# A change to a kernel

A Trainium2 kernel in raw Bass. Each change is traced through the code before it is run; then its result is given, and at the end why.

## The inputs

From the reference program:

~~~python
D_MODEL = 1024
BATCH = 1
SEQ = 256
DEPTH = 1
CHUNK = 64
N_MIXERS = 3
PLE_DIM = 256
D_FF = 4 * D_MODEL
NORM_EPS = 1e-6
SSM_GROUP = 16
SSM_GROUPS = D_MODEL // SSM_GROUP
SSM_STATE = 64
DT_MIN = 1e-3
DT_MAX = 1e-1
CONV_WIDTH = 3
FOX_HEAD_DIM = 64
FOX_HEADS = D_MODEL // FOX_HEAD_DIM
Q_BLOCK = 128
N_SSM_LAYERS = len(range(0, DEPTH, N_MIXERS))
N_CONV_LAYERS = len(range(1, DEPTH, N_MIXERS))
N_FOX_LAYERS = len(range(2, DEPTH, N_MIXERS))
DEPTH_2 = 2
GRID_W = 64
CTX_LEN = 256
HEAD_DIM = 64
BRANCH_WIDTH = D_MODEL // 2
FOURIER_GROUP_DIM = 64
FOURIER_GROUPS = BRANCH_WIDTH // FOURIER_GROUP_DIM
CONV_WIDTH_2 = BRANCH_WIDTH
CONV_KERNEL = 31
GQA_Q_HEADS = BRANCH_WIDTH // HEAD_DIM
GQA_GROUP = 4
GQA_KV_HEADS = GQA_Q_HEADS // GQA_GROUP
DIFF_QK_DIM = HEAD_DIM
DIFF_V_DIM = 2 * HEAD_DIM
DIFF_HEADS = BRANCH_WIDTH // DIFF_V_DIM
N_BRANCH = 4
FFN_HIDDEN = -(-8 * D_MODEL // (3 * 256)) * 256
ROPE_BASE = 10000.0
AXIS_ROT_DIM = HEAD_DIM // 2
EPS = 1e-6
def setup_inputs(seed=0):
    out = dict(first_inputs(seed))
    for name, value in second_inputs(seed + 1).items():
        if name != "x":
            out[name + "_2"] = value
    return out
def setup_inputs(seed=0):
    import zlib
    import numpy as np
    out = dict(_drawn_inputs(seed))
    spreads = {}
    factors = {'norm_ple': 8.0,
     'ssm_lam_re': 8.0,
     'ssm_lam_im': 2.874,
     'ssm_log_dt': 2.889,
     'ssm_b_re': 3.976,
     'ssm_b_im': 3.963,
     'ssm_c_re': 4.088,
     'ssm_c_im': 3.996,
     'norm_mix_2': 8.0,
     'conv_b_2': 8.0,
     'conv_ln_g_2': 8.0,
     'conv_ln_b_2': 8.0,
     'q_norm_2': 8.0,
     'k_norm_2': 8.0,
     'lam_q1_2': 4.267,
     'lam_k1_2': 3.067,
     'lam_q2_2': 3.862,
     'lam_k2_2': 5.504,
     'diff_norm_2': 8.0,
     'norm_ffn_2': 6.947,
     'final_norm_2': 2.908}
    for name, (base, spread) in spreads.items():
        noise = np.random.default_rng([zlib.crc32(name.encode()), seed]).standard_normal(out[name].shape)
        drawn = base * np.exp(spread * noise) if base else spread * noise
        out[name] = __import__('jax').numpy.asarray(drawn.astype(out[name].dtype))
    for name, factor in factors.items():
        out[name] = (out[name] * factor).astype(out[name].dtype)
    return out
~~~

## The kernel

This version passes the check below. Parts that the changes do not touch are left out, as marked.

~~~python
from contextlib import ExitStack
import numpy as np
import concourse.bass as bass
from concourse import mybir
F32 = mybir.dt.float32
F32R = mybir.dt.float32r
I32 = mybir.dt.int32
ALU = mybir.AluOpType
ACT = mybir.ActivationFunctionType
AX_X = mybir.AxisListType.X
P = 128
D = 1024
KD = D // P
SEQ = 256
# ... lines 15 to 18 left out
GROUPS, GH, STATE = 64, 16, 64
CH = 8
NCH = SEQ // CH
PAIRS = GROUPS // 2
LAYERS = 2
BW = 512
TAPS = 31
# ... lines 26 to 31 left out
C_ID, C_DFT, C_DIM, C_ROPE, C_EYE, C_SEL, C_END = 0, 128, 640, 896, 1024, 1040, 1072
C_REP, C_CHK, C_ALL = 1072, 1200, 1216
REP, CHK = 128, 256
RING = 4
SLOT = 2048
# ... lines 37 to 62 left out
    def add(self, ins):
        ins.then_inc(self.sem, 1)
        self.n += 1
        return ins
    def value(self):
        return self.n
    def wait(self):
        self.eng.wait_ge(self.sem, self.value())
# ... lines 71 to 75 left out
def build(nc, A, out, spill):
    ctx = ExitStack()
    with ctx:
        base = [nc.sbuf_base]
        def at(name, shape, dt=F32, offset=None):
            off = base[0] if offset is None else offset
            off = (off + 31) // 32 * 32
            t = nc.alloc_sbuf_tensor_at(name, shape, dt, offset=off)
            size = 4
            for s in shape[1:]:
                size *= s
            if offset is None:
                base[0] = off + size
            return t, off, off + size
        def sb(name, shape, dt=F32):
            return at(name, shape, dt)[0]
        def sem(name):
            return ctx.enter_context(nc.semaphore(name))
        const = sb("const", [P, C_END])
# ... lines 95 to 106 left out
        wh = sb("wh", [P, 2, SLOT], F32R)
        wl = sb("wl", [P, 2, SLOT], F32R)
# ... lines 109 to 111 left out
        gb = ctx.enter_context(nc.psum_tensor("gb", [P, 4, 512], F32))
        mb = ctx.enter_context(nc.psum_tensor("mb", [P, 4, 512], F32))
# ... lines 114 to 128 left out
        F = part_b("F", [P, 2, 8, 2, CH, GH])
# ... lines 130 to 133 left out
        F2 = at("F2", [P, 8, 2, CH, GH], F32, offset=arena0 + 32768)[0]
        gl = at("gl", [P, KD, 512], F32, offset=arena0)[0][:, :, 256:512].rearrange("p (s k) t -> p s k t", s=2)
        part_c = area(arena0 + 32768 + 8192, arena0 + 32768 + 16384)
        aP = part_c("aP", [P, CH + 1, 2, PAIRS])
        sq = part_c("sq", [P, D])
        tE = sq
        ss = part_c("ss", [P, 4, 2])
        chk = part_c("chk", [P, 2, GH])
        fac = part_c("fac", [P, NCH])
        sine = part_c("sine", [P, 1])
        part_w = area(arena0 + 32768 + 16384, arena0 + 65536)
        Bb = part_w("Bb", [P, 2, PAIRS, GH])
        Ct = part_w("Ct", [P, 2, PAIRS, 2 * GH])
        pw = part_w("pw", [P, CH + 1, 2, PAIRS])
        aS = part_w("aS", [P, 2, 2, PAIRS])
        part_d = area(arena1, end)
# ... lines 150 to 156 stand in the diff
        cnat = at("cnat", [P, 2, 4, P], F32, offset=toep_at + 8192)[0]
        u_at = part_d.mark[0]
        U = part_d("U", [P, GROUPS, NCH])
        gain = at("gain", [P, PAIRS, GH], F32, offset=u_at)[0]
        s_at = part_d.mark[0]
# ... lines 162 to 169 stand in the diff
        adat = part_d("adat", [P, 256])
        part_m = area(arena1, end)
        th = part_m("th", [P, 2, 512])
# ... lines 173 to 248 left out
        s_small = sem("selectors_loaded")
# ... lines 250 to 255 left out
        s_Db = sem("skip_gain_loaded")
        s_Bn = sem("b_and_mixer_gain_loaded")
        s_lt = sem("lambda_transposed")
        s_vt = sem("vectors_transposed")
        s_ct5 = sem("c_transposed")
        s_vc = sem("vectors_copied")
        s_Ctc = sem("c_copied")
        s_lc = sem("lambda_copied")
        s_th = sem("silu_tanh_ready")
        s_chk = sem("rstd_by_chunk_ready")
        s_fp5 = sem("factors_multiplied")
        s_fac = sem("factors_copied")
# ... lines 268 to 273 left out
        s_at = sem("ada_group_selected")
        hi_ready = sem("weights_hi_ready")
        w_ready = sem("weights_lo_ready")
# ... lines 277 to 279 left out
        s_dve = sem("dve_step")
# ... lines 281 to 287 left out
        s_F = sem("F_ready")
# ... lines 289 to 291 left out
        s_E = sem("E_ready")
        s_ss = sem("squares_summed")
        s_U = sem("U_transposed")
        s_Uc = sem("U_copied")
        s_Vc = sem("V_copied")
        s_sk = sem("skip_ready")
        s_S = sem("states_ready")
        s_K = sem("K_multiplied")
# ... lines 300 to 330 left out
        s_x1 = sem("residual_added")
# ... lines 332 to 404 left out
        p_glu = phase("glu", 8, 4, lambda it, j: cols(glu, it * 512 + (j // 2) * 256 + (0 if j % 2 else D)),
# ... lines 406 to 456 left out
        m0 = u0 = 0
        for p in phases:
            p.m0, p.u0, p.g = m0, u0, []
# ... lines 460 to 468 stand in the diff
        p_glu.g += [EARLY_ADA + i for i in range(EARLY_GLU)]
        ada_after, ada_tail = {}, {}
        ada_g = [n if n < EARLY_ADA else n + EARLY_GLU for n in range(FIRST_ADA)]
        def ring_ada():
            ada_g.append(len(RINGSEQ))
# ... lines 474 to 480 stand in the diff
                p.g.append(len(RINGSEQ))
                RINGSEQ.append(("w", p, i))
                if i == 1 and previous in ada_tail:
                    ada_tail[previous].append(ring_ada())
                if (p.name, i) in INLINE:
# ... lines 486 to 502 left out
        def raw_half(p, it, j, h):
            kt, n = half_shape(p, j)
            r = rawv(p.g[it * p.body + j] % RING, p.kts[j], p.cols)
            return r[:, :, h * P:h * P + P] if p.cols == 256 else r[:, h * kt:(h + 1) * kt, :]
        def split_half(t, p, j, h):
            kt, n = half_shape(p, j)
# ... lines 509 to 515 stand in the diff
        def load(sp, g):
            if g == 0:
                sp.wait_ge(s_U, 1)
            if g >= RING:
                last = RINGSEQ[g - RING]
                if last[0] == "ada":
                    sp.wait_ge(ada_used, last[1] + 1)
                else:
                    sp.wait_ge(w_ready, 2 * (last[1].m0 + last[2] + 1))
            now = RINGSEQ[g]
            if now[0] == "ada":
                l, b = divmod(now[1], ADA)
                sp.dma_start(rawv(g % RING, KD), cols(wada[l], b * 256)).then_inc(landed[g % RING], 16)
            else:
                p, (it, j) = now[1], divmod(now[2], now[1].body)
                if in_two(g):
                    for e, src in enumerate(p.halves(it, j)):
                        sp.dma_start(rawv(g % RING, p.kts[j], p.cols)[64 * e:64 * e + 64], src)\
                            .then_inc(landed[g % RING], 16)
                    return
                sp.dma_start(rawv(g % RING, p.kts[j], p.cols), p.src(it, j)).then_inc(landed[g % RING], 16)
        def toep_dma(sp):
            sp.wait_ge(s_Kc, 2)
            for j in range(CH - 1):
                low = GH * (CH - 1 - j)
                sp.dma_start(toep[low:P, j, :, :], toep[0:P - low, CH - 1, :, :]).then_inc(s_T, 16)
# ... lines 542 to 552 left out
        def ada_block(pe, n):
            i, (n0, n1) = next((i, g) for i, g in enumerate(GROUPS_ADA) if g[0] <= n < g[1])
            ring_landed(pe, ada_g[n])
            if n == n0 and i == 3:
                pe.wait_ge(s_mod, 2)
            W, b, o = rawv(ada_g[n] % RING, KD), n - n0, ada_acc[i]
            for k in range(KD):
                c = 32 * (k % 4)
                ins = nc.tensor.matmul(o[c:c + 32, :], sc[:, k, 30 - 2 * b:62 - 2 * b], W[:, k, :],
                                       start=(b == 0 and k < 4), stop=(n == n1 - 1 and k >= 4))
            ins.then_inc(ada_used, 1)
# ... lines 564 to 581 left out
        def _(sp):
            sp.dma_start(const[:, 0:C_DFT], A["consts"][:, 0:C_DFT]).then_inc(s_const, 16)
# ... lines 584 to 592 left out
            sp.dma_start(lnat[:, 0, :], A["ssm_lam_re"][0].rearrange("(q g) p -> q (g p)", g=2)).then_inc(s_lnat, 16)
            sp.wait_ge(s_lnat, 16 * 3)
            xc = A["x"][0].rearrange("(c j) d -> j c d", j=CH)
            for ri, name in enumerate(("ssm_b_re", "ssm_b_im")):
                bn = A[name][0].rearrange("(q g) p h -> (g p) q h", g=2)
                for r in range(2):
                    sp.dma_start(Bn[:, ri, 16 * r:16 * r + 16, :], bn[:, 16 * r:16 * r + 16, :]).then_inc(s_Bn, 16)
            rowg = A["norm_mix"][0].rearrange("(q g h) -> g q h", g=2, h=GH)
            for g in range(2):
                sp.dma_start(gain[64 * g:64 * g + 64, :, :], rowg[g].partition_broadcast(64)).then_inc(s_Bn, 16)
            for j in range(CH):
                sp.dma_start(h32[:, CH - 1 - j, :], xc[j]).then_inc(s_h32[j // 2], 16)
            sp.dma_start(xnat[:, :, :], A["x"][0].rearrange("(a p) d -> p a d", p=P)).then_inc(s_xnat, 16)
            c_im = A["ssm_c_im"][0].rearrange("(r q g) h p -> r g q h p", r=4, g=2)
# ... lines 607 to 613 stand in the diff
            for r, n, k in vec:
                sp.dma_start(vnat[r:r + k, 0, :], rows(n)).then_inc(s_vnat, 16)
                nd += 1
            for l in range(LAYERS):
                sp.dma_start(vnat[0:TAPS * 4, 1 + l, :],
                             A["conv_w_2"][l].rearrange("k (t p) -> (k t) p", p=P)).then_inc(s_vnat, 16)
                nd += 1
            r = 0
            for n, k in vec3:
                sp.dma_start(vnat[r:r + k, 3, :], rows(n)).then_inc(s_vnat, 16)
# ... lines 624 to 636 stand in the diff
                if g == TOEP_AT:
                    toep_dma(sp)
                for l in range(LAYERS):
                    here = x[:, :, 0:layer_T(l)]
                    if g == L2[l]["zf"].g[1]:
                        sp.wait_ge(s_xf, l + 1)
                        sp.dma_start(spill[:, :, 0:layer_T(l)], here).then_inc(s_xs, 16)
                    if g == L2[l]["b", 3].g[6]:
                        sp.wait_ge(s_xs, 16 * (l + 1))
                        sp.wait_ge(s_ott, l + 1)
                        sp.dma_start(here, spill[:, :, 0:layer_T(l)]).then_inc(s_xd, 16)
# ... lines 648 to 650 left out
            sp.wait_ge(s_out, 16 * 4)
# ... lines 652 to 689 left out
        def gemm_act(act, p, evac, before=None, tail=None, split_first=True):
            def turn(it):
                for j in range(p.body):
# ... lines 693 to 696 left out
                    late = tail is not None and i >= p.n - 2
# ... lines 698 to 786 left out
        def norm_pe(pe, n, ring, dg, late=None):
# ... lines 788 to 821 left out
            def step(ins):
                T1.add(ins)
                T1.wait()
# ... lines 825 to 838 left out
            def step(ins):
                T1.add(ins)
                T1.wait()
# ... lines 842 to 902 left out
        def squares(T1, ring, f, nf, ts, more=None):
# ... lines 904 to 909 left out
            dst = ring[:, a, ts] if f < 2 else ring[:, f % 2:f % 2 + nf, ts]
# ... lines 911 to 924 left out
        def operand_act(act, n, ring, shift=None):
            _, T, _ = NORMS[n]
            for k in range(KD):
# ... lines 928 to 930 left out
                else:
                    for i, part in enumerate(parts(T)):
                        dst = xh[:, k, home(n, T) if T == SEQ else part]
# ... lines 934 to 1188 left out
        def heads_act(act, l, name, nt, more=None, ahead_of=None):
            p = L2[l][name]
            def evac(it, j):
                multiplied(act, p, it, j)
                src = tview(p, j, nt)
                if name == "gq":
                    dst = gq[:, 0:nt, :].rearrange("p t (i e d) -> p t i e d", i=4, e=2)[:, :, :, j, :]
                    src = src.rearrange("p t (i d) -> p t i d", i=4)
                else:
                    buf = {"zf": zf, "gkv": gkv, "dq": dq, "dk": dk, "dv": dv}[name]
                    dst = buf[:, 0:nt, j * 256:(j + 1) * 256]
# ... lines 1200 to 1219 left out
        def heads_pe(pe, l, name, nt, between=None):
            p = L2[l][name]
            for j in range(p.n):
# ... lines 1223 to 1228 left out
                H = wh[:, m % 2, :].rearrange("p (h k n) -> p k h n", h=2, k=KD)
                L = wl[:, m % 2, :].rearrange("p (h k n) -> p k h n", h=2, k=KD)
# ... lines 1231 to 1327 left out
        def final_transposes(it, j):
            p = L2[LAYERS - 1]["f2", 1]
            i = 4 * it + j
            for k in ([i - 1] if i else []) + ([KD - 1] if i == KD - 1 else []):
                wait_drained(nc.tensor, p, k // 4, k % 4, 1)
                for a in range(2):
                    dst = gb[:, 1, a * P:a * P + P] if k == KD - 1 else mb[:, 2 * a + k // 4, (k % 4) * P:(k % 4) * P + P]
# ... lines 1335 to 1342 left out
        def branch4(pe, l, b, before=None):
# ... lines 1344 to 1407 left out
        def ffn2_pe(pe, p, T, pairs, after=None):
            def turn(it):
                for j in range(p.body):
# ... lines 1411 to 1413 left out
                    for k in range(kt):
# ... lines 1415 to 1417 left out
                        if kk == 0:
                            pe.wait_ge(w_ready, it * (2 * p.body) + (2 * m + h + 1))
                            H, L = split_half(wh, p, j, h), split_half(wl, p, j, h)
                        XH, XL = fhh[:, k, home("layer", T)], fhl[:, k, home("layer", T)]
# ... lines 1422 to 1571 left out
            def step(ins):
                D1.add(ins)
                D1.wait()
# ... lines 1575 to 1599 left out
        def layer_dve(dve, D1, l):
# ... lines 1601 to 1606 left out
            def step(ins):
                D1.add(ins)
                D1.wait()
# ... lines 1610 to 1688 left out
            def tap_steps():
                for k in range(TAPS):
                    for f in range(4):
# ... lines 1692 to 1697 left out
                        else:
# ... lines 1699 to 1701 left out
                            src, dst = m if k > FROM_PSUM else a, m if FROM_PSUM <= k < TAPS - 1 else a
# ... lines 1703 to 1707 left out
            FROM_PSUM = (TAPS_FIRST + TAPS_ZF + TAPS_EARLY + TAPS_DFT + 3 * TAPS_0) // 4
# ... lines 1709 to 1717 left out
            def zf_sums(j):
                p = q["zf"]
                late = tview(p, j, nt)[:, 1:nt:2]
# ... lines 1721 to 1760 left out
            def branch_dve(b, between=None):
                p = q["b", b]
                for it in range(2):
                    for j in range(0, 4, 2):
# ... lines 1765 to 1771 left out
                        dst = mix[:, 2 * pair:2 * pair + 2, 0:T]
# ... lines 1773 to 1909 left out
        def _(act):
            A1 = Tally(act, s_act)
            act.dma_start(lnat[:, 3, 0:2], A["ssm_log_dt"][0].rearrange("(q g) -> q g", g=2)).then_inc(s_lnat, 16)
            act.dma_start(lnat[:, 1, :], A["ssm_lam_im"][0].rearrange("(q g) p -> q (g p)", g=2)).then_inc(s_lnat, 16)
# ... lines 1914 to 1916 left out
            nc.scalar.copy(sm[:, 0:3, :], mb[:, 1, 0:96].rearrange("p (a q) -> p a q", a=3)).then_inc(s_lc, 1)
# ... lines 1918 to 1920 left out
            act.sem_inc(s_dt, 1)
# ... lines 1922 to 1929 left out
            act.sem_inc(s_sin, 1)
# ... lines 1931 to 1942 left out
            act.sem_inc(s_ss, 1)
            act.wait_ge(s_xt, 1)
# ... lines 1945 to 1964 stand in the diff
            act.wait_ge(s_vz, 2)
            A1.add(nc.scalar.activation(sc[:, :, 30:31], vecs[:, V_C:V_C + 8].rearrange("p (k o) -> p k o", o=1),
# ... lines 1967 to 1970 left out
            act.sem_inc(s_th, 1)
            def v_copy(r):
# ... lines 1973 to 1980 stand in the diff
                    act.wait_ge(s_w1u, q - 3)
                nc.scalar.copy(w1[:, q % 4, :, :], gb[:, 1 + q % 2, 0:256].rearrange("p (r m) -> p r m", r=2))\
# ... lines 1983 to 1990 left out
            act.wait_ge(s_K, 1)
            lags = toep[:, CH - 1, :, :].rearrange("p (q b) h -> p b q h", b=2)
            for b in range(2):
                nc.scalar.copy(lags[:, b, :, :], mb[:, b, :].rearrange("p (q h) -> p q h", h=GH)).then_inc(s_Kc, 1)
            for j in range(EARLY_GLU):
                if j == 1:
                    act.wait_ge(s_E, 4)
# ... lines 1998 to 2056 left out
        def _(pool):
# ... lines 2058 to 2060 left out
            nc.gpsimd.memset(Ct[:, :, :, GH:], 0.0).then_inc(s_vz, 1)
            nc.gpsimd.memset(zeros[:, :, :], 0.0).then_inc(s_vz, 1)
            pool.wait_ge(s_lnat, 16 * 3)
            c_re = A["ssm_c_re"][0].rearrange("(r q g) h p -> r g q h p", r=4, g=2)
            for r in range(4):
                for g in range(2):
                    pool.dma_start(cnat[:, 0, r, 64 * g:64 * g + 64], c_re[r, g]).then_inc(s_cnat, 16)
            pool.dma_start(Db, A["ssm_d"][0].rearrange("(k g h) -> k g h", k=4, h=GH)
# ... lines 2069 to 2074 stand in the diff
                P1.wait()
            g_ = nc.gpsimd
            pool.wait_ge(s_pw, 1)
            pstep(g_.tensor_copy(aP[:, 1, :, :], pw[:, CH, :, :]))
            for n, lo in ((1, 2), (2, 3), (4, 5)):
# ... lines 2080 to 2082 left out
                dr, di = (aP[:, lo:lo + n, ri, :] for ri in range(2))
                tmp = sm[:, 20:20 + n, :]
                P1.add(g_.tensor_tensor(dr, ar, br, ALU.mult))
                pstep(g_.tensor_tensor(tmp, ai, bi, ALU.mult))
                P1.add(g_.tensor_tensor(dr, dr, tmp, ALU.subtract))
# ... lines 2088 to 2094 stand in the diff
                pj = [pw[:, 1:CH + 1, k, q].rearrange("p j q -> p q j").unsqueeze(3).to_broadcast(shape) for k in range(2)]
                lw = [Ct[:, k, q, 0:GH].unsqueeze(2).to_broadcast(shape) for k in range(2)]
                tmp = tE[:, :].rearrange("p (q j h) -> p q j h", q=8, h=GH)
                dst = E[:, 8 * r:8 * r + 8, ri, :, :]
                P1.add(g_.tensor_tensor(dst, pj[0], lw[ri], ALU.mult))
                pstep(g_.tensor_tensor(tmp, pj[1], lw[1 - ri], ALU.mult))
                pstep(g_.tensor_tensor(dst, dst, tmp, (ALU.add, ALU.subtract)[ri]))
            pool.wait_ge(s_Ctc, 2)
            pool.wait_ge(s_Bb, 1)
            pool.wait_ge(s_U, 1)
            e_half(0, 0)
            pool.wait_ge(s_th, 1)
            for s_ in range(2):
                o = V_C + 8 * s_
                pstep(g_.tensor_scalar(sc[:, :, 30 + s_], sc[:, :, 30 + s_], 0.5, 0.5, ALU.mult, ALU.add))
                pstep(g_.tensor_tensor(sc[:, :, 30 + s_], sc[:, :, 30 + s_], vecs[:, o:o + 8], ALU.mult))
# ... lines 2111 to 2120 stand in the diff
                    for f in range(0, KD // 2, 2):
                        if f == 0:
                            pool.wait_ge(s_cxt, 2)
                            pool.wait_ge(s_cxc, 1)
                        xs = x[:, f:f + 2, SEQ:SEQ + CTX]
                        P1.wait()
# ... lines 2127 to 2131 left out
                    P1.wait()
                    pool.sem_inc(s_cq, 1)
                def turn(it, p=p):
                    for j in range(p.body):
# ... lines 2136 to 2138 left out
                        if p is p_glu and it == 0 and j == EARLY_GLU:
                            pool.wait_ge(w_ready, 2 * EARLY_GLU)
# ... lines 2141 to 2146 left out
                        for h in range(2):
                            pool.wait_ge(hi_ready, it * (2 * p.body) + (2 * m + h + 1))
                            nc.gpsimd.tensor_tensor(split_half(wl, p, j, h), raw_half(p, it, j, h),
                                                    split_half(wh, p, j, h).bitcast(F32), ALU.subtract)\
                                .then_inc(w_ready, 1)
# ... lines 2152 to 2154 left out
        def gemm_pe(pe, p, T, X, need=None, after=None, lead=()):
            def products(o, H, L, k, XH, XL, st, sp_):
                nc.tensor.matmul(o, H[:, k, :], XH, start=st, stop=False)
                nc.tensor.matmul(o, H[:, k, :], XL, start=False, stop=False)
                return nc.tensor.matmul(o, L[:, k, :], XH, start=False, stop=sp_)
            def leading():
# ... lines 2161 to 2164 left out
                for k in range(kt):
                    need(0, 0, k)
                    XH, XL = X(0, k)
# ... lines 2168 to 2173 left out
            def turn(it):
                for j in range(p.body):
# ... lines 2176 to 2183 left out
                    for b in range(2):
                        if it == 0 and (j, b) in lead:
                            continue
                        pe.wait_ge(w_ready, it * (2 * p.body) + (2 * m + b + 1))
                        H, L = split_half(wh, p, j, b), split_half(wl, p, j, b)
                        for k in range(kt):
                            if need is not None and b == 0:
                                need(it, j, k)
                            XH, XL = X(j, kb * kt + k)
# ... lines 2193 to 2205 left out
        def _(pe):
# ... lines 2207 to 2211 left out
            pe.wait_ge(s_ldt, 1)
            nc.tensor.transpose(mb[:, 1, 64:96], lnat[:, 2, :], ident[0:PAIRS, 0:PAIRS]).then_inc(s_lt, 1)
            def warm(n, bank):
# ... lines 2215 to 2221 stand in the diff
                    ins = nc.tensor.transpose(gb[:, k // 2, (k % 2) * 256 + a * P:(k % 2) * 256 + a * P + P],
# ... lines 2223 to 2245 stand in the diff
                ins = nc.tensor.transpose(gb[:, 1, a * P:a * P + P], vnat[:, a, :], ident)
            ins.then_inc(s_vt, 1)
            warm(2, 2)
            pe.wait_ge(s_vc, 1)
            def w1_transposes(q):
                if q % 8 == 0:
                    pe.wait_ge(s_F, q // 8 + 1)
# ... lines 2253 to 2269 left out
            pe.wait_ge(s_Uc, 1)
            for q in range(PAIRS + 1):
                if q < PAIRS:
# ... lines 2273 to 2282 stand in the diff
                for blk in range(4):
                    for ri in range(2):
                        for c in range(4):
                            q = 16 * i + 4 * blk + c
                            for b, rows in enumerate(halves):
# ... lines 2288 to 2292 left out
            def k_back(i):
# ... lines 2294 to 2300 left out
                                               start=False, stop=(i == 1 and blk == 3))
                if i == 1:
                    ins.then_inc(s_K, 1)
# ... lines 2304 to 2319 stand in the diff
            pe.wait_ge(s_Kc, 2)
            pe.wait_ge(s_Vc, 4)
            def y_products(d):
                if d >= 2:
                    pe.wait_ge(s_yv, d - 1)
                if d % 2 == 0:
                    pe.wait_ge(s_E, d // 2 + 1)
# ... lines 2327 to 2331 left out
                for ri in range(2):
                    for c in range(4):
                        q = 4 * d + c
                        for b, rows in enumerate(halves):
                            ins = nc.tensor.matmul(o[c][b], S[rows, :, ri, q], E[rows, q, ri, :, :],
                                                   start=False, stop=(ri == 1))
# ... lines 2338 to 2345 stand in the diff
                        pe.wait_ge(s_xl, 8 * n + k + 1)
                return need
            def selection(group, at):
                return lambda i: ada_select(pe, group) if i == at else None
# ... lines 2350 to 2398 left out
        def _(dve):
            D1 = Tally(dve, s_dve)
            v = nc.vector
            def step(ins):
                D1.add(ins)
                D1.wait()
# ... lines 2405 to 2445 left out
            dve.sem_inc(s_pw, 1)
# ... lines 2447 to 2461 left out
            cf = [sm[:, k, :].unsqueeze(2).to_broadcast([P, PAIRS, GH]) for k in (15, 17)]
            cmul(Bb[:, 0, :, :], Bb[:, 1, :, :], Bn[:, 0, :, :], Bn[:, 1, :, :], cf[0], cf[1],
                 tE[:, 0:PAIRS * GH].rearrange("p (q h) -> p q h", h=GH))
# ... lines 2465 to 2470 stand in the diff
            for a in range(2):
# ... lines 2472 to 2536 stand in the diff
            Vg = V[:, :, :, :].rearrange("p (g i) r q -> p g i r q", i=8)
            def advance(nxt, cur, add, i, n):
                t = tS[:, 0:n, :, :]
                ar = aP[:, (1, CH)[i], 0, :].unsqueeze(1).unsqueeze(1).to_broadcast([P, n, 2, PAIRS])
# ... lines 2541 to 2565 left out
            dve.wait_ge(s_E, 3)
# ... lines 2567 to 2569 left out
            L = [Sg[:, 1:G4, 1:8, ri, :] for ri in range(2)]
            t0, t1 = (a[:, 0:(G4 - 1) * 7 * PAIRS].rearrange("p (g n q) -> p g n q", g=G4 - 1, q=PAIRS)
                      for a in (w1[:, :, :, :].rearrange("p a r m -> p (a r m)"), tE))
            for ri, op in ((0, ALU.subtract), (1, ALU.add)):
                D1.add(v.tensor_tensor(t0, pa[0], c0[ri], ALU.mult))
                step(v.tensor_tensor(t1, pa[1], c0[1 - ri], ALU.mult))
# ... lines 2576 to 2587 stand in the diff
                            mb[:, 2 * (d % 2):2 * (d % 2) + 2, 0:P].rearrange("p a (j h) -> p j a h", j=CH))\
                    .then_inc(s_yv, 1)
# ... lines 2590 to 2597 left out
            def gelu_lo(d):
                dve.wait_ge(s_xh, d + 1)
                v.scalar_tensor_tensor(xl[:, d, home("glu", SEQ)], gl[:, d % 2, 3, :], 0.5,
                                       xh[:, d, home("glu", SEQ)].bitcast(F32),
                                       ALU.mult, ALU.subtract).then_inc(s_xl, 1)
            for d in range(KD + 1):
# ... lines 2604 to 2606 left out
                    gelu_gate(d - 1)
                if d < KD:
# ... lines 2609 to 2614 stand in the diff
                    for j in range(0, p.body, 2):
                        s = (j // 2) % 2
# ... lines 2617 to 2630 left out
                dve.sem_inc(s_res, 1)
# ... lines 2632 to 2691 left out
def kernel(**inputs):
# ... lines 2693 to 2695 left out
    arrays, A = {}, {}
    for name in _INS + ["consts"]:
        a = np.ascontiguousarray(shape_constants() if name == "consts" else inputs[name])
        arrays[f"in_{name}"] = a
        A[name] = nc.dram_tensor(f"in_{name}", a.shape, mybir.dt.from_np(a.dtype), kind="ExternalInput").ap()
# ... lines 2701 to 2705 left out
~~~

## The check

Each version is built for the chip and then run in the instruction-level simulator with its race detector on. The run must end, and the outputs must be finite and agree with the reference within bounds. A version can fail by a data race, a semaphore race, a deadlock, NaN or inf, wrong values, a read of memory that it has not written, or a refusal by the build. The simulator fills memory that was never written with NaN and refuses most reads of bytes that still belong to an earlier tile. The race detector takes semaphore waits and drains, with what follows from them, as order. Queue order serves between TensorE's matmuls and transposes, except in the row-tile case below; on another engine it does not order a compute instruction's write after an earlier compute instruction's read, whatever the distance. It also counts as data races, when nothing orders them, two engines on one PSUM bank and 32-partition quadrant, reads included; two matmuls from different row tiles of one tiling mode into one bank and quadrant; and two Pool instructions in which different Q7 cores both read or both write the same 16 partitions, the cores being counted from each operand's start partition. A wait on an engine's compute instruction covers its earlier compute instructions. Most reads of SBUF or PSUM bytes last written under another tensor's name are refused, padding included.

## Change 1, to the kernel above

~~~diff
--- before.py
+++ after.py
@@ -150,7 +150,8 @@
         E = part_d("E", [P, PAIRS, 2, CH, GH])
         toep_at = part_d.mark[0]
         toep = part_d("toep", [P, CH, GROUPS, GH])
-        Fg = [F[:, 0], F[:, 1], F2, E[:, 24:32]]
+        F3 = x[:, :, SEQ:SEQ + 256].rearrange("p q (r j h) -> p q r j h", r=2, j=CH)
+        Fg = [F[:, 0], F[:, 1], F2, F3]
         h32 = at("h32", [NCH, CH, D], F32, offset=arena1)[0]
         xg = at("xg", [NCH, GROUPS, CH, GH], F32, offset=raw_at)[0]
         xnat = at("xnat", [P, 2, D], F32, offset=toep_at)[0]
@@ -162,8 +163,8 @@
         S = part_d("S", [P, NCH, 2, PAIRS])
         Bn = at("Bn", [P, 2, PAIRS, GH], F32, offset=s_at)[0]
         zeros = at("zeros", [P, GROUPS, GH], F32, offset=s_at + 4096)[0]
-        Db = x[0:GH, 0:4, SEQ:SEQ + 256].rearrange("p k (g h) -> p k g h", h=GH)
-        Dg = x[0:GH, 4:8, SEQ:SEQ + 256].rearrange("p k (g h) -> p k g h", h=GH)
+        Db = at("Db", [P, 4, GH, GH], F32, offset=s_at + 8192)[0][0:GH]
+        Dg = at("Dg", [P, 4, GH, GH], F32, offset=u_at + 2048)[0][0:GH]
         KT = at("KT", [P, 4, 2, 256], F32, offset=arena0)[0]
         part_d.mark[0] = (end - 3008) // 32 * 32
         sc = part_d("sc", [P, KD, 62])
@@ -460,9 +461,9 @@
             m0 += p.n
             u0 += p.n // p.units
         ADA = 24
-        GROUPS_ADA = ((0, 12), (12, 24), (24, 40), (40, 48))
+        GROUPS_ADA = ((0, 14), (14, 24), (24, 40), (40, 48))
         FIRST_ADA = GROUPS_ADA[0][1]
-        EARLY_ADA, EARLY_GLU = 5, 2
+        EARLY_ADA, EARLY_GLU = 10, 2
         RINGSEQ = [("ada", n) for n in range(EARLY_ADA)]
         RINGSEQ += [("w", p_glu, i) for i in range(EARLY_GLU)]
         RINGSEQ += [("ada", n) for n in range(EARLY_ADA, FIRST_ADA)]
@@ -474,7 +475,7 @@
             RINGSEQ.append(("ada", len(ada_g) - 1))
             return len(ada_g) - 1
         INLINE = [(name, i) for name, n in (("mlp1", 16), ("mlp2", 16)) for i in range(1, n, 2)]
-        INLINE += [(name, i) for name in ("mlp1", "mlp2") for i in (2, 6, 10, 14)]
+        INLINE += [("mlp1", 2), ("mlp1", 6), ("mlp1", 10), ("mlp1", 14), ("mlp2", 2), ("mlp2", 8)]
         previous = None
         for p in phases:
             for i in range(len(p.g), p.n):
@@ -509,7 +510,8 @@
             o = h * (SLOT // 2)
             return t[:, (p.m0 + j) % 2, o:o + kt * n].rearrange("p (k n) -> p k n", k=kt)
         NVEC = 5 + 2 + 9
-        TOEP_AT = 7
+        TOEP_AT = 12
+        BEFORE_ZEROS = 4
         TABLES_AT = 40
         def layer_T(l):
             return SEQ + CTX if l == 0 else SEQ
@@ -607,7 +609,7 @@
             for r in range(4):
                 for g in range(2):
                     sp.dma_start(cnat[:, 1, r, 64 * g:64 * g + 64], c_im[r, g]).then_inc(s_gn, 16)
-            sp.dma_start(const[:, C_EYE:C_END], A["consts"][:, C_EYE:C_END]).then_inc(s_small, 16)
+            sp.dma_start(const[:, C_SEL:C_END], A["consts"][:, C_SEL:C_END]).then_inc(s_small, 16)
             sp.dma_start(const[:, REP:CHK + GH], A["consts"][:, C_REP:C_ALL]).then_inc(s_small, 16)
             sp.wait_ge(s_vz, 1)
             nd = 0
@@ -624,13 +626,15 @@
                 r += k
                 nd += 1
             assert nd == NVEC
+            for g in range(BEFORE_ZEROS):
+                load(sp, g)
             sp.wait_ge(s_vz, 4)
             sp.wait_ge(s_ss, 1)
             sp.wait_ge(s_ct5, 1)
             for j in range(CH - 1):
                 low = GH * (CH - 1 - j)
                 sp.dma_start(toep[0:low, j, :, :], zeros[0:low, :, :]).then_inc(s_T0, 16)
-            for g in range(len(RINGSEQ)):
+            for g in range(BEFORE_ZEROS, len(RINGSEQ)):
                 if g == TABLES_AT:
                     sp.wait_ge(s_fp5, 1)
                     sp.dma_start(const[:, C_DFT:C_EYE], A["consts"][:, C_DFT:C_EYE]).then_inc(s_tab, 16)
@@ -1945,20 +1949,17 @@
             nc.scalar.copy(x[:, :, 0:SEQ], gb[:, :, :].rearrange("p b (k t) -> p (b k) t", k=2)).then_inc(s_x1, 1)
             def f_row_zero(r):
                 act.wait_ge(s_Bb, 1)
-                if r == 3:
-                    act.wait_ge(s_U, 1)
                 if r == 2:
                     act.wait_ge(s_vt, 1)
                 for ri in range(2):
                     nc.scalar.copy(Fg[r][:, :, ri, 0, :], Bb[:, ri, 8 * r:8 * r + 8, :]).then_inc(s_F0, 1)
+            act.wait_ge(s_fp5, 1)
+            nc.scalar.copy(fac[:, :], gb[:, 3, 0:NCH]).then_inc(s_fac, 1)
+            f_row_zero(0)
             act.wait_ge(s_ct5, 1)
             act.wait_ge(s_vz, 3)
             nc.scalar.copy(Ct[:, 0, :, 0:GH], gb[:, 1, :].rearrange("p (q h) -> p q h", h=GH)).then_inc(s_Ctc, 1)
             nc.scalar.mul(Ct[:, 1, :, 0:GH], gb[:, 2, :].rearrange("p (q h) -> p q h", h=GH), -1.0).then_inc(s_Ctc, 1)
-            act.wait_ge(s_fp5, 1)
-            nc.scalar.copy(fac[:, :], gb[:, 3, 0:NCH]).then_inc(s_fac, 1)
-            f_row_zero(0)
-            f_row_zero(1)
             act.wait_ge(s_vt, 1)
             nc.scalar.copy(vecs[:, :], gb[:, 1, 0:480]).then_inc(s_vc, 1)
             act.wait_ge(s_vc, 1)
@@ -1973,8 +1974,8 @@
                 act.wait_ge(s_w1u, 8 * (r + 1))
                 nc.scalar.copy(V[:, :, :, 8 * r:8 * r + 8].rearrange("p c r q -> p q r c"),
                                mb[:, r, :].rearrange("p (q r c) -> p q r c", r=2, c=NCH)).then_inc(s_Vc, 1)
-            f_row_zero(2)
-            f_row_zero(3)
+            for r in (1, 2, 3):
+                f_row_zero(r)
             for q in range(PAIRS):
                 act.wait_ge(s_w1t, q + 1)
                 if q >= 4:
@@ -2069,6 +2070,7 @@
                            .partition_broadcast(GH)).then_inc(s_Db, 16)
             pool.dma_start(Dg, A["norm_mix"][0].rearrange("(k g h) -> k g h", k=4, h=GH)
                            .partition_broadcast(GH)).then_inc(s_Db, 16)
+            pool.dma_start(const[0:GH, C_EYE:C_SEL], A["consts"][0:GH, C_EYE:C_SEL]).then_inc(s_Db, 16)
             P1 = Tally(pool, s_pool)
             def pstep(ins):
                 P1.add(ins)
@@ -2088,7 +2090,15 @@
                 pstep(g_.tensor_tensor(di, ar, bi, ALU.mult))
                 pstep(g_.tensor_tensor(tmp, ai, br, ALU.mult))
                 pstep(g_.tensor_tensor(di, di, tmp, ALU.add))
+            for i, n in enumerate((1, CH)):
+                P1.add(g_.tensor_scalar(aS[:, i, 0, :], aP[:, n, 1, :], -1.0, None, ALU.mult))
+                P1.add(g_.tensor_copy(aS[:, i, 1, :], aP[:, n, 1, :]))
+            P1.wait()
             pool.sem_inc(s_aP, 1)
+            pool.wait_ge(s_Db, 48)
+            pstep(g_.tensor_tensor(Db, Db, Dg, ALU.mult))
+            g_.tensor_tensor(Db, Db, const[0:GH, C_EYE:C_SEL].unsqueeze(1).unsqueeze(1)
+                             .to_broadcast([GH, 4, GH, GH]), ALU.mult).then_inc(s_sk, 1)
             def e_half(r, ri):
                 q = slice(8 * r, 8 * r + 8)
                 shape = [P, 8, CH, GH]
@@ -2111,10 +2121,11 @@
             pool.sem_inc(s_sc, 1)
             e_half(0, 1)
             pool.sem_inc(s_E, 1)
-            for r in (1, 2):
-                e_half(r, 0)
-                e_half(r, 1)
-                pool.sem_inc(s_E, 1)
+            e_half(1, 0)
+            e_half(1, 1)
+            pool.sem_inc(s_E, 1)
+            e_half(2, 0)
+            pool.sem_inc(s_E, 1)
             pool.wait_ge(s_S, 1)
             for p in phases:
                 if p is L2[0]["cv"]:
@@ -2215,7 +2226,7 @@
                 for _ in range(n):
                     nc.tensor.matmul(gb[:, bank, :], ones[:, :], ones[:, :].unsqueeze(1).to_broadcast([P, 4, P]),
                                      start=True, stop=True)
-            warm(5, 3)
+            warm(21, 3)
             pe.wait_ge(s_xnat, 16)
             for k in range(KD):
                 for a in range(2):
@@ -2223,23 +2234,24 @@
                                               xnat[:, a, k * P:k * P + P], ident)
             ins.then_inc(s_xt, 1)
             pe.wait_ge(s_lc, 1)
+            pe.wait_ge(s_F, 1)
             pe.wait_ge(s_xg, CH)
             for g in range(GROUPS):
                 ins = nc.tensor.transpose(mb[:, g // 16, (g % 16) * NCH:(g % 16) * NCH + NCH],
                                           xg[:, g, :, :], ident[0:NCH, 0:NCH])
             ins.then_inc(s_U, 1)
             pe.wait_ge(s_x1, 1)
+            pe.wait_ge(s_small, 32)
+            pe.wait_ge(s_chk, 1)
+            for a in range(2):
+                ins = nc.tensor.matmul(gb[:, 3, GH * a:GH * a + GH], const[:, REP:CHK], chk[:, a, :], start=True, stop=True)
+            ins.then_inc(s_fp5, 1)
             pe.wait_ge(s_cnat, 16 * 8)
             pe.wait_ge(s_gn, 16 * 8)
             for ri in range(2):
                 for r in range(4):
                     ins = nc.tensor.transpose(gb[:, 1 + ri, r * P:r * P + P], cnat[:, ri, r, :], ident)
             ins.then_inc(s_ct5, 1)
-            pe.wait_ge(s_small, 32)
-            pe.wait_ge(s_chk, 1)
-            for a in range(2):
-                ins = nc.tensor.matmul(gb[:, 3, GH * a:GH * a + GH], const[:, REP:CHK], chk[:, a, :], start=True, stop=True)
-            ins.then_inc(s_fp5, 1)
             pe.wait_ge(s_vnat, 16 * NVEC)
             pe.wait_ge(s_Ctc, 2)
             for a in range(4):
@@ -2273,10 +2285,10 @@
                     w1_transposes(q)
                 if q:
                     v_products(q - 1)
-                if q in (8, 16, 24):
+                if q in (8, 12, 16, 20):
                     if q == 8:
                         pe.wait_ge(s_sc, 1)
-                    ada_block(pe, q // 8 - 1)
+                    ada_block(pe, q // 4 - 2)
             halves = (lo_, hi_)
             def k_products(i):
                 banks = (gb[:, 1:3, :], mb[:, 2:4, :])[i]
@@ -2304,16 +2316,20 @@
             pe.wait_ge(s_Ctc, 2)
             pe.wait_ge(s_w1, PAIRS)
             k_products(0)
+            ada_block(pe, 4)
             pe.wait_ge(s_Vc, 4)
             k_products(1)
+            ada_block(pe, 5)
             pe.wait_ge(s_sk, 1)
             for b in range(2):
                 nc.tensor.matmul(mb[:, b, :], ident[0:GH, :],
                                  Db.rearrange("p k (q b) h -> p b k q h", b=2)[:, b], start=True, stop=False)
+            ada_block(pe, 6)
             k_back(0)
             k_back(1)
-            for n in range(3, EARLY_ADA):
+            for n in range(7, EARLY_ADA):
                 ada_block(pe, n)
+            warm(7, 1)
             pe.wait_ge(s_S, 1)
             pe.wait_ge(s_T0, 16 * (CH - 1))
             pe.wait_ge(s_T, 16 * (CH - 1))
@@ -2338,8 +2354,11 @@
                 ins.then_inc(s_Y, 1)
             for d in range(KD):
                 y_products(d)
-                if EARLY_ADA + d < FIRST_ADA:
-                    ada_block(pe, EARLY_ADA + d)
+                late = ((0,), (1,), (), (2,), (), (), (3,), ())[d]
+                for b in late:
+                    ada_block(pe, EARLY_ADA + b)
+                if not late and d < KD - 1:
+                    warm(1, 1)
             def operand(n):
                 def need(it, j, k):
                     if j == 0 and it == 0:
@@ -2465,6 +2484,45 @@
             step(v.tensor_tensor(Bb[:, :, :, :], Bb[:, :, :, :],
                                  gain[:, :, :].unsqueeze(1).to_broadcast([P, 2, PAIRS, GH]), ALU.mult))
             dve.sem_inc(s_Bb, 1)
+            def products(dst, low, r, j0, J, chunks, ops, bank):
+                for q0, q1 in chunks:
+                    n = q1 - q0
+                    shape = [P, n, J, GH]
+                    pv = bank[:, 0:2 * J * n].rearrange("p (r j q) -> p r j q", r=2, j=J)
+                    t = bank[:, 2 * J * n:2 * J * n + n * J * GH].rearrange("p (q j h) -> p q j h", q=n, h=GH)
+                    for ri in range(2):
+                        D1.add(v.tensor_copy(pv[:, ri], pw[:, j0:j0 + J, ri, 8 * r + q0:8 * r + q1]))
+                    D1.wait()
+                    pj = [pv[:, k].rearrange("p j q -> p q j").unsqueeze(3).to_broadcast(shape) for k in range(2)]
+                    lw = [low[:, k, 8 * r + q0:8 * r + q1, 0:GH].unsqueeze(2).to_broadcast(shape) for k in range(2)]
+                    for ri, op in ops:
+                        d = dst[ri][:, q0:q1]
+                        D1.add(v.tensor_tensor(d, pj[0], lw[ri], ALU.mult))
+                        step(v.tensor_tensor(t, pj[1], lw[1 - ri], ALU.mult))
+                        step(v.tensor_tensor(d, d, t, op))
+            def f_group(r):
+                if r == 1:
+                    dve.wait_ge(s_x1, 1)
+                if r == 2:
+                    dve.wait_ge(s_vt, 1)
+                products([Fg[r][:, :, ri, 1:CH, :] for ri in range(2)], Bb, r, 1, CH - 1, ((0, 4), (4, 8)),
+                         ((0, ALU.subtract), (1, ALU.add)), gb[:, 0, :] if r else mb[:, 0, :])
+                dve.sem_inc(s_F, 1)
+            def e_beside(r, ri):
+                products([E[:, 8 * r:8 * r + 8, k, :, :] for k in range(2)], Ct, r, 1, CH, ((0, 3), (3, 6), (6, 8)),
+                         ((ri, (ALU.add, ALU.subtract)[ri]),), gb[:, 0, :])
+            def e_last(r, ri):
+                q = slice(8 * r, 8 * r + 8)
+                shape = [P, 8, CH, GH]
+                pj = [pw[:, 1:CH + 1, k, q].rearrange("p j q -> p q j").unsqueeze(3).to_broadcast(shape)
+                      for k in range(2)]
+                lw = [Ct[:, k, q, 0:GH].unsqueeze(2).to_broadcast(shape) for k in range(2)]
+                tmp = tE[:, :].rearrange("p (q j h) -> p q j h", q=8, h=GH)
+                d = E[:, q, ri, :, :]
+                D1.add(v.tensor_tensor(d, pj[0], lw[ri], ALU.mult))
+                step(v.tensor_tensor(tmp, pj[1], lw[1 - ri], ALU.mult))
+                step(v.tensor_tensor(d, d, tmp, (ALU.add, ALU.subtract)[ri]))
+            f_group(0)
             dve.wait_ge(s_ss, 1)
             rsqrt(D1, ss[:, 1, :], ss[:, 2, :], ss[:, 3, :], ss[:, 0, :], ss[:, 0, :], 1.0 / D, EPS)
             dve.wait_ge(s_small, 32)
@@ -2472,65 +2530,21 @@
                 D1.add(v.tensor_scalar(chk[:, a, :], const[:, CHK:CHK + GH], ss[:, 2, a:a + 1], None, ALU.mult))
             D1.wait()
             dve.sem_inc(s_chk, 1)
-            def outer(dst, j0, r, low, op0, op1):
-                q = slice(8 * r, 8 * r + 8)
-                pj = [pw[:, j0:j0 + CH, ri, q][:, 0:dst[0].shape[2]].rearrange("p j q -> p q j").unsqueeze(3)
-                      .to_broadcast([P, 8, dst[0].shape[2], GH]) for ri in range(2)]
-                lw = [low[:, ri, q, 0:GH].unsqueeze(2).to_broadcast([P, 8, dst[0].shape[2], GH]) for ri in range(2)]
-                tmp = tE[:, 0:8 * dst[0].shape[2] * GH].rearrange("p (q j h) -> p q j h", q=8, h=GH)
-                for ri, op in ((0, op0), (1, op1)):
-                    D1.add(v.tensor_tensor(dst[ri], pj[0], lw[ri], ALU.mult))
-                    step(v.tensor_tensor(tmp, pj[1], lw[1 - ri], ALU.mult))
-                    step(v.tensor_tensor(dst[ri], dst[ri], tmp, op))
-            def f_group(r):
-                if r == 0:
-                    dve.wait_ge(s_x1, 1)
-                if r == 2:
-                    dve.wait_ge(s_vt, 1)
-                if r == 3:
-                    dve.wait_ge(s_U, 1)
-                J = CH - 1
-                pv = gb[:, 0, 0:16 * J].rearrange("p (r j q) -> p r j q", r=2, j=J)
-                for ri in range(2):
-                    D1.add(v.tensor_copy(pv[:, ri], pw[:, 1:CH, ri, 8 * r:8 * r + 8]))
-                D1.wait()
-                for ri, op in ((0, ALU.subtract), (1, ALU.add)):
-                    for q0, q1 in ((0, 3), (3, 6), (6, 8)):
-                        n = q1 - q0
-                        shape = [P, n, J, GH]
-                        tmp = gb[:, 0, 16 * J:16 * J + n * J * GH].rearrange("p (q j h) -> p q j h", q=n, h=GH)
-                        pj = [pv[:, k, :, q0:q1].rearrange("p j q -> p q j").unsqueeze(3).to_broadcast(shape)
-                              for k in range(2)]
-                        lw = [Bb[:, k, 8 * r + q0:8 * r + q1, :].unsqueeze(2).to_broadcast(shape) for k in range(2)]
-                        dst = Fg[r][:, q0:q1, ri, 1:CH, :]
-                        D1.add(v.tensor_tensor(dst, pj[0], lw[ri], ALU.mult))
-                        step(v.tensor_tensor(tmp, pj[1], lw[1 - ri], ALU.mult))
-                        step(v.tensor_tensor(dst, dst, tmp, op))
-                dve.sem_inc(s_F, 1)
-            def e_group(r):
-                dve.wait_ge(s_K, 1)
-                dve.wait_ge(s_E, 3)
-                outer([E[:, 8 * r:8 * r + 8, ri, :, :] for ri in range(2)], 1, r, Ct, ALU.add, ALU.subtract)
-                dve.sem_inc(s_E, 1)
-            f_group(0)
             dve.wait_ge(s_U, 1)
             dve.wait_ge(s_fac, 1)
+            dve.wait_ge(s_sk, 1)
             step(v.tensor_tensor(U[:, :, :], mb[:, :, :].rearrange("p b (g c) -> p (b g) c", c=NCH),
                                  fac[:, :].unsqueeze(1).to_broadcast([P, GROUPS, NCH]), ALU.mult))
             dve.sem_inc(s_Uc, 1)
             f_group(1)
             f_group(2)
             f_group(3)
-            dve.wait_ge(s_Db, 32)
-            step(v.tensor_tensor(Db, Db, Dg, ALU.mult))
-            v.tensor_tensor(Db, Db, const[0:GH, C_EYE:C_SEL].unsqueeze(1).unsqueeze(1)
-                            .to_broadcast([GH, 4, 16, GH]), ALU.mult).then_inc(s_sk, 1)
+            dve.wait_ge(s_Ctc, 2)
+            e_beside(2, 1)
+            e_beside(3, 0)
             dve.wait_ge(s_T0, 16 * (CH - 1))
             D1.add(v.memset(S[:, 0, :, :], 0.0))
             dve.wait_ge(s_aP, 1)
-            for i, n in enumerate((1, CH)):
-                D1.add(v.tensor_scalar(aS[:, i, 0, :], aP[:, n, 1, :], -1.0, None, ALU.mult))
-                D1.add(v.tensor_copy(aS[:, i, 1, :], aP[:, n, 1, :]))
             D1.wait()
             G4 = NCH // 8
             Sg = S[:, :, :, :].rearrange("p (g i) r q -> p g i r q", i=8)
@@ -2576,12 +2590,15 @@
                 step(v.tensor_tensor(L[ri], L[ri], t0, ALU.add))
                 step(v.tensor_tensor(L[ri], L[ri], t1, op))
             dve.sem_inc(s_S, 1)
-            e_group(3)
-            for j in range(EARLY_GLU):
-                for h in range(2):
-                    dve.wait_ge(hi_ready, 2 * j + h + 1)
-                    v.tensor_tensor(split_half(wl, p_glu, j, h), raw_half(p_glu, 0, j, h),
-                                    split_half(wh, p_glu, j, h).bitcast(F32), ALU.subtract).then_inc(w_ready, 1)
+            e_last(3, 1)
+            dve.sem_inc(s_E, 1)
+            def gate_lo(j, h):
+                dve.wait_ge(hi_ready, 2 * j + h + 1)
+                v.tensor_tensor(split_half(wl, p_glu, j, h), raw_half(p_glu, 0, j, h),
+                                split_half(wh, p_glu, j, h).bitcast(F32), ALU.subtract).then_inc(w_ready, 1)
+            dve.wait_ge(s_K, 1)
+            gate_lo(0, 0)
+            gate_lo(0, 1)
             def turn_y(d):
                 dve.wait_ge(s_Y, d + 1)
                 v.transpose(gl[:, d % 2, 0, :].rearrange("p (c j) -> p j c", j=CH),
@@ -2609,6 +2626,8 @@
                     gelu_argument(d)
                 if d:
                     gelu_lo(d - 1)
+                if d in (1, 3):
+                    gate_lo(1, d // 2)
             def gated_residual(p, T, more=None):
                 trips = p.n // p.body
                 def turn(it):
~~~

### Trace

1. Hunks in order.
 - F3 becomes x[:, :, 256:512] instead of E[:, 24:32]. Db moves to s_at+8192 and Dg to u_at+2048, both out of x.
 - GROUPS_ADA becomes (0,14),(14,24),…, EARLY_ADA becomes 10, and INLINE loses two entries.
 - TOEP_AT becomes 12. BEFORE_ZEROS=4 puts ring loads ahead of the zero DMAs.
 - The EYE columns load only to partitions 0..15, on the Pool queue, under s_Db.
 - - ACT: fac and f_row_zero(0) move earlier, f_row_zero(1) later.
 - Pool: takes over aS and the Db products, and loses e_half(2,1).
 - PE: more warm matmuls, a wait on s_F, fp5 before ct5, ada blocks spread out.
 - DVE: `products`, f_group(0) early in mb bank 0, e_beside in gb bank 0, e_last, and gate_lo split.

2. F3 shape and life. x[:, :, 256:512] is [P,8,256], and 2*8*16=256, so the split is legal. The name stays x. Row j=0 comes from ACT (`f_row_zero(3)`) and rows 1..7 from DVE (`Fg[r][:, :, ri, 1:CH, :]`), so every byte is written before the transposes. Db and Dg no longer write there. The context later lands in the same columns. Pool reads it after s_cxt and s_cxc; the copy that writes it is left out. In the ACT program the w1 copies wait `s_w1t, q + 1` through q=31, and s_K follows, so the F3 transposes are complete before any later ACT instruction.

3. Db and Dg bytes. S is 32*2*32*4=8192 bytes from s_at. Bn takes 0..4095, zeros 4096..8191, Db 8192..12287, so Db is clear of S. The room below `(end - 3008)` cannot be formed, because end is left out. Dg takes u_at+2048..6143; gain ends at u_at+2048. Does U overwrite Dg while Pool reads it? U's multiply follows `dve.wait_ge(s_sk, 1)`, and s_sk is attached to Pool's last product, after the Dg read was waited by pstep. That is ordered.

4. Pool products. `pool.wait_ge(s_Db, 48)` equals three DMAs of 16. The operands start at partition 0 with 16 rows, so one Q7 core is involved throughout. All are in SBUF. Each read of a previous result has a pstep before it. For EYE, only partitions 0..15 are read, and those are loaded. The DFT load covers 128..1023 and EYE starts at 1024. SP still gives s_small two DMAs, matching 32.

5. aS. aP[1] and aP[8] are complete after the doubling loop's last pstep. Four aS writes are followed by P1.wait and then s_aP. DVE waits for s_aP before advancing. No DVE writer of aS remains.

6. `products`, PSUM use. For F: n=4, J=7 gives 56+448=504 words of 512. For E: n=3, J=8 gives 48+384=432. Each tensor_tensor has one PSUM input: (pj, lw), (pj, lw), then (d, t). The Trainium skill's PSUM page permits one tensor input from PSUM for VectorE, and fp32 writes. pv is waited before it is read, and the final step of a chunk waits before the next chunk rewrites pv.

7. Bank collisions. f_group(0) uses mb bank 0 while PE does lambda transposes in mb bank 1, warm(21,3) in gb bank 3, and the x transposes in gb. U transposes begin at mb bank 0; `pe.wait_ge(s_F, 1)` precedes them. f_group(1) enters gb bank 0 after s_x1, when ACT has read the x transposes. PE then uses gb 1 and 2 for ct5, gb 1 for vt, gb 3 for fp5, and gb 1 and 2 for w1. e_beside stays in gb 0 while k_products(0) uses gb 1:3. The address of ada_acc is left out. In the passing kernel an ada block at q=8 could already run beside f_group(2) in gb 0, which contradicts acc[0] being there.

8. fp5 moved ahead of ct5. It writes gb 3 after `s_x1`, so ACT's read of that bank is complete. ACT now waits fp5, copies fac, then waits ct5, the same order as PE's. chk comes after f_group(0), which waits for none of these. No cycle arises. Before ada writes, PE has waited s_Uc, which follows DVE's `s_fac` wait.

9. E and tE. Pool writes halves (0,0),(0,1),(1,0),(1,1),(2,0); DVE writes (2,1),(3,0),(3,1). All eight are covered. Pool raises s_E to 3, DVE waits 3 before touching tE, and later raises 4. e_beside uses PSUM scratch, so it may overlap Pool. y_products(4) waits s_E 3, but half (2,1) came from DVE: PE's wait on s_S covers it. d=6 waits 4, covering e_last. E overlays h32; e_beside follows DVE's s_U wait, and PE waited s_xg before that.

10. Ring loads. RINGSEQ is ada 0..9 at g0..9, glu 0,1 at g10,11, ada 10..13 at g12..15. load(0) waits s_U, which ends the xg reads. s_U depends on Bn, gain, h32 and f_group(0); these loads are all issued before SP reaches that wait, and f_group(0) needs no later one. The zero DMAs keep s_vz, s_ss and s_ct5. Ada 0..3 run at q=8,12,16,20, then 4,5,6 around K, 7..9 after k_back. At g=12 SP waits s_Kc; K needs ada only through 6, so SP cannot block it.

11. Does splitting gate_lo deadlock? g14 needs w_ready 2, given before the y loop. g15 needs 4, given at DVE's d=3. PE wants ada 13 at d=6, after y_products(6), which needs s_yv 5. DVE at d=3 needs only Y up to 4. ACT's hi for j=1 needs s_E 4, from e_last, and g11, which needs ada 7. All advance. Pool waits w_ready 4 before its own lo parts, so the increments stay ordered.

12. Warm in gb bank 1. k_back consumes the first K products, so their evacuation from gb 1 is behind PE; its wait is in left-out lines. y results are read from mb banks 2 and 3 by DVE, not gb 1.

13. Ada regrouping. FIRST_ADA=14 leaves 34. INLINE falls from 24 to 22, so the other 12 are unchanged. With b at most 13, `30 - 2 * b` is at least 4. In mlp1 the twelve inline blocks are 18..29, so group 2 starts at i=9, after group 1 ended at i=7. Could block 24 hit a bank where group 1 is still being read? ada_acc, the selection points and their waits are left out; only group 3 waits s_mod. This remains the least visible point, and no printed line shows a fault.

14. F[:,0] is now written before s_x1. The old wait is explained by gb 0, now replaced by mb 0; other tenants of part_b are left out.

15. No fault follows from the printed lines. The riskiest new access is Dg inside U, closed by `dve.wait_ge(s_sk, 1)`; next is mb bank 0, closed by `pe.wait_ge(s_F, 1)`. The residue is the group 1 to group 2 hand-over and the unseen room for Db. The forecast is a pass.

Verdict before the run: it passes the check (chance of passing: 66 in 100).

### Result

The version passed the check. It also gave the right result on a Trainium2 chip.

## Why change 1 passed

A near version failed with a data race:

~~~text
PsumBankConflict: PSUM bank conflict (core 0): PE WRITE(gb) and the earlier DVE READ(gb) both use PSUM bank 0, partitions 0-31, and nothing orders them: the earlier instruction is DVE instruction #162 and engine PE is only synchronized with DVE instructions through #132.
Prior Instruction I-18885 : DVE TensorTensor wait:S[dve_step]>=159 out=[dt.float32@E_81_set+7680:[[8192, 128], [256, 2], [1, 128]]] in=[dt.float32@E_81_set+7680:[[8192, 128], [256, 2], [1, 128]], dt.float32@gb_set+32:[[2048, 128], [1, 256]]] op=AluOpType.add  update:S[dve_step]++1
[cut]
~~~

From that version to this one:

~~~diff
--- before.py
+++ after.py
@@ -2330,5 +2330,5 @@
             for n in range(7, EARLY_ADA):
                 ada_block(pe, n)
-            warm(7, 0)
+            warm(7, 1)
             pe.wait_ge(s_S, 1)
             pe.wait_ge(s_T0, 16 * (CH - 1))
~~~

The tightest spot is the idle-time matmuls before the state scan's result. DVE's `e_beside(2, 1)` and `e_beside(3, 0)` use `gb[:, 0, :]` as scratch. PE executes `warm(7, 1)` ahead of `pe.wait_ge(s_S, 1)`, the printed wait that would cover that scratch, since `dve.sem_inc(s_S, 1)` follows both calls. Only the bank number separates the engines: `warm` writes `gb[:, bank, :]`, here bank 1.

The near version differs solely in `warm(7, 0)`. Its message names DVE #162, adding E at +7680 and gb at +32. 7680/256 = 30, so q = 30 and 31; 2·8·2 = 32 is the scratch offset for a two-wide chunk. That is the closing `add` of `e_beside(3, 0)`. PE was synchronized only through #132. The PE instruction is cut from the message; likely it is the first of the seven warm matmuls.

The rule is the message's: two engines on one PSUM bank and quadrant need an order, reads included. The Trainium skill's PSUM page agrees and reports a hardware error. Bank 1 held the first K products; the wait behind their evacuation is in left-out lines. The near version on a chip: not run.

The trace in hindsight. Steps 7 and 12 decide it: `e_beside` in gb 0, warm in gb 1. They did not remark that the seven matmuls precede `s_S`, and step 15 ranked Dg inside U as riskiest instead.

Step 12 is false where it says "y results are read from mb banks 2 and 3": `mb[:, 2 * (d % 2):2 * (d % 2) + 2, 0:P]` gives banks 0 and 1 for even d, 2 and 3 for odd. Its conclusion, not gb 1, stands. Step 13 is false where it says "With b at most 13": group (24, 40) has 16 blocks, so b reaches 15 and `30 - 2 * b` reaches 0, which is still inside `sc`.

Step 12's evacuation wait, step 13's ada_acc and selection points, and step 3's room for Db rested on left-out lines; step 7's bank for ada_acc was inferred. The pass settles these doubts for the simulator's check, and the chip gave the right result.

To carry over. When filler matmuls are added and another engine borrows a PSUM bank as scratch, compare the filler's bank with that scratch up to the wait that covers its last read.
